# A change to a kernel

A Trainium2 kernel in raw Bass. Each change is traced through the code before it is run; then its result is given, and at the end why.

## The inputs

From the reference program:

~~~python
D_MODEL = 1024
BATCH = 1
SEQ = 512
DEPTH = 1
D_MIX = D_MODEL
MLSTM_WIDTH = D_MIX // 2
N_MLSTM_HEADS = 4
HEAD_DIM = MLSTM_WIDTH // N_MLSTM_HEADS
POOL_WIDTH = D_MIX - MLSTM_WIDTH
POOL_WINDOWS = (2, 4, 8, 16)
N_POOL_GROUPS = len(POOL_WINDOWS)
POOL_GROUP_DIM = POOL_WIDTH // N_POOL_GROUPS
CONV_WIDTH = 4
CHUNK = 64
D_FF = 2816
EPS = 1e-6
OFF_QK = 0
OFF_V = 2 * MLSTM_WIDTH
OFF_O = 3 * MLSTM_WIDTH
OFF_G = 4 * MLSTM_WIDTH
OFF_P = OFF_G + 2 * N_MLSTM_HEADS
D_IN_PROJ = OFF_P + POOL_WIDTH
kernel_name = "hymba_mlstm_pool_macaron"
_drawn_inputs = setup_inputs
def setup_inputs(seed: int = 0) -> dict:
    key = jax.random.key(seed)
    ks = jax.random.split(key, 24)
    nrm = lambda k, shape, scale: jax.random.normal(k, shape, jnp.float32) * scale
    gain = lambda k, shape: 1.0 + 0.1 * jax.random.normal(k, shape, jnp.float32)
    col_scale = jnp.ones((D_IN_PROJ,), jnp.float32).at[OFF_G:OFF_P].set(0.1)
    w_in = nrm(ks[5], (DEPTH, D_MODEL, D_IN_PROJ), D_MODEL ** -0.5) * col_scale
    b_i = nrm(ks[6], (DEPTH, N_MLSTM_HEADS), 0.1)
    b_f = jnp.linspace(3.0, 6.0, N_MLSTM_HEADS, dtype=jnp.float32)[None, :] + nrm(ks[7], (DEPTH, N_MLSTM_HEADS), 0.1)
    return {
        "x": nrm(ks[0], (BATCH, SEQ, D_MODEL), 1.0),
        "ffn1_norm": gain(ks[1], (DEPTH, D_MODEL)),
        "ffn1_w_gate": nrm(ks[2], (DEPTH, D_MODEL, D_FF), D_MODEL ** -0.5),
        "ffn1_w_up": nrm(ks[3], (DEPTH, D_MODEL, D_FF), D_MODEL ** -0.5),
        "ffn1_w_down": nrm(ks[4], (DEPTH, D_FF, D_MODEL), D_FF ** -0.5),
        "mix_norm": gain(ks[8], (DEPTH, D_MODEL)),
        "w_in": w_in,
        "b_gates": jnp.concatenate([b_i, b_f], axis=-1),
        "conv_w": nrm(ks[9], (DEPTH, CONV_WIDTH, 2 * MLSTM_WIDTH), CONV_WIDTH ** -0.5),
        "conv_b": nrm(ks[10], (DEPTH, 2 * MLSTM_WIDTH), 0.01),
        "mh_norm": gain(ks[11], (DEPTH, MLSTM_WIDTH)),
        "pool_w": nrm(ks[12], (DEPTH, N_POOL_GROUPS, POOL_GROUP_DIM, POOL_GROUP_DIM), POOL_GROUP_DIM ** -0.5),
        "pool_scale": gain(ks[13], (DEPTH, POOL_WIDTH)),
        "w_out": nrm(ks[14], (DEPTH, D_MIX, D_MODEL), D_MIX ** -0.5),
        "ffn2_norm": gain(ks[15], (DEPTH, D_MODEL)),
        "ffn2_w_gate": nrm(ks[16], (DEPTH, D_MODEL, D_FF), D_MODEL ** -0.5),
        "ffn2_w_up": nrm(ks[17], (DEPTH, D_MODEL, D_FF), D_MODEL ** -0.5),
        "ffn2_w_down": nrm(ks[18], (DEPTH, D_FF, D_MODEL), D_FF ** -0.5),
        "final_norm": gain(ks[19], (D_MODEL,)),
    }
def setup_inputs(seed=0):
    import zlib
    import numpy as np
    out = dict(_drawn_inputs(seed))
    spreads = {}
    factors = {'conv_b': 24.57}
    for name, (base, spread) in spreads.items():
        noise = np.random.default_rng([zlib.crc32(name.encode()), seed]).standard_normal(out[name].shape)
        drawn = base * np.exp(spread * noise) if base else spread * noise
        out[name] = __import__('jax').numpy.asarray(drawn.astype(out[name].dtype))
    for name, factor in factors.items():
        out[name] = (out[name] * factor).astype(out[name].dtype)
    return out
~~~

## The kernel

This version passes the check below. Parts that the changes do not touch are left out, as marked.

~~~python
from contextlib import ExitStack
import numpy as np
import concourse.bass as bass
from concourse import mybir
F32 = mybir.dt.float32
F32R = mybir.dt.float32r
I32 = mybir.dt.int32
ALU = mybir.AluOpType
ACT = mybir.ActivationFunctionType
P = 128
T = 512
D = 1024
KD = D // P
# ... lines 14 to 16 left out
TB = T // P
# ... lines 18 to 24 left out
UNIT = 8 * P
SLOTS = 4
RAWS = 2
DN_UNITS = 3
PLAIN = (4, 2)
NSP = (FB - PLAIN[0], FB - PLAIN[1])
SB = (0, NSP[0])
UPP1 = 0
DN1 = UPP1 + 2 * PLAIN[0]
MIX = DN1 + DN_UNITS * KD
QK_UNIT = [MIX + i for i in (1, 2, 3, 4, 6, 7, 9, 10)]
V_UNIT = [MIX + i for i in (5, 8, 11, 12)]
O_UNIT = MIX + 13
PL_UNIT = O_UNIT + HEADS
WO_UNIT = PL_UNIT + HEADS
UPP2 = WO_UNIT + KD
DN2 = UPP2 + 2 * PLAIN[1]
N_UNITS = DN2 + DN_UNITS * KD
SUP = (N_UNITS, N_UNITS + 2 * NSP[0])
AFTER = (DN1, DN2)
N_ROWS = N_UNITS + 2 * (NSP[0] + NSP[1])
PLAIN_BANKS = ((0, 1), (2, 3), (4, 5), (6, 1))
HALF = T // 2
KH = KD // 2
PLACE = {1: 0, 5: 1, 6: 2, 2: 3, 7: 4, 4: 5, 3: 7}
# ... lines 50 to 56 stand in the diff
MEAN_AT = (4, 5, 5, 3, 4)
V_GAIN = 0
V_CONVW = V_GAIN + 4 * KD
V_CONVB = V_CONVW + 4 * KD
V_MH = V_CONVB + KD
V_PSC = V_MH + HEADS
V_BG = V_PSC + HEADS
V_MEAN_D = V_BG + 1
V_MEAN_H = V_MEAN_D + 1
V_INV = V_MEAN_H + 1
N_VEC = V_INV + HEADS * MAXWIN
S_OFF = {0: 0, 1: 512, 3: 896, 2: 1024}
S_COLS = 1280
def build_layer(nc, weights, pool_w, x_t, vecs, consts, out):
    ctx = ExitStack()
    with ctx:
        def sb(name, shape, dt=F32):
            return ctx.enter_context(nc.sbuf_tensor(name, shape, dt))
        def sem(name):
            return ctx.enter_context(nc.semaphore(name))
        raw = sb("raw", [P, RAWS, UNIT])
        sums = sb("sums", [P, 4, T])
        w_hi = sb("w_hi", [P, SLOTS, UNIT], F32R)
        w_lo = sb("w_lo", [P, SLOTS, UNIT], F32R)
# ... lines 81 to 85 left out
        QK, VB, SC, PO, PW, NM, SEL = 0, 8, 12, 15, 17, 18, 19
        work = sb("work", [P, 5, T])
        rinv = sb("rinv", [P, T])
        vec = sb("vec", [P, N_VEC])
# ... lines 90 to 105 left out
        with ExitStack() as start_only:
            first4 = start_only.enter_context(nc.sbuf_tensor("first4", [P, KD, T], F32))
        arena = sb("arena", [P, 6, T])
        key_sum = sb("key_sum", [P, T])
        ps = ctx.enter_context(nc.psum_tensor("ps", [P, 8, T], F32))
# ... lines 111 to 120 left out
        ps_a = ps[:, 7, 0:HALF]
        ps_b = (ps[:, 4, 0:HALF], ps[:, 5, 0:HALF])
        ps_c = (ps[:, 6, 0:HALF], ps[:, 0, 0:HALF])
        XP = FB - KH
        sq, ssq = (work[:, 2], work[:, 3]), work[:, 4]
        zeros = sums[:, 0]
        probs = arena[:, 0:3].rearrange("p a n -> p (a n)")[:, 0:S_COLS]
        r_diag, t1, sqn = arena[:, 3], arena[:, 4], arena[:, 5]
        r_all = (work[:, 4], work[:, 3])
        gate_of = (work[:, 0], work[:, 1])
        pool_u = (work[:, 2], work[:, 0])
        pool_sums = ((work[:, 3], work[:, 4]), (arena[:, 0], arena[:, 1]))
        neg_m = (act_hi[0:HEADS, NM], act_lo[0:HEADS, NM])
        sel = act_hi[0:HEADS, SEL]
        p_hi = act_hi[:, SC:SC + 3].rearrange("p a n -> p (a n)")[:, 0:S_COLS]
        p_lo = act_lo[:, SC:SC + 3].rearrange("p a n -> p (a n)")[:, 0:S_COLS]
        ps_sc = ps[:, 2:5].rearrange("p a n -> p (a n)")[:, 0:S_COLS]
        ps_num, ps_col, ps_rep = ps[:, 5], ps[:, 6], ps[:, 7]
        qk_bank = (1, 4, 3)
        v_bank = (0, 7, 5, 6)
        r_bank = (2, 7, 7, 7)
        def proj_bank(i):
            return (1 + i) % 2
        raw_in = [sem(f"raw_in{i}") for i in range(RAWS)]
        x_in = [sem(f"x_in{i}") for i in range(KD)]
        first_in = [sem(f"first_in{i}") for i in range(KD)]
        vec_in, const_in, pw_in, stored = sem("vec_in"), sem("const_in"), sem("pw_in"), sem("stored")
        first_hi, first_lo = sem("first_hi"), sem("first_lo")
        early_hi, early_lo, half_used = sem("early_hi"), sem("early_lo"), sem("half_used")
        hi_made, lo_made, unit_used = sem("hi_made"), sem("lo_made"), sem("unit_used")
        x_new, xhi_made, xg_made = sem("x_new"), sem("xhi_made"), sem("xg_made")
        pool_sq = sem("pool_sq")
        sq_made, ssq_made, ssq_zero = sem("sq_made"), sem("ssq_made"), sem("ssq_zero")
        ms_made, rep_made, rinv_made = sem("ms_made"), sem("rep_made"), sem("rinv_made")
        col_step = sem("col_step")
        gate_scaled, silu_made = sem("gate_scaled"), sem("silu_made")
        prod_made, act_hi_made, act_made = sem("prod_made"), sem("act_hi_made"), sem("act_made")
        b1_made, t_step, t_hi_made, te_made, b11_made = sem("b1_made"), sem("t_step"), sem("t_hi_made"), sem("te_made"), sem("b11_made")
        blk_in = [sem(f"blk_in{i}") for i in range(4)]
        s_made = {i: sem(f"s{i}_made") for i in (1, 2, 3, 4)}
        f_hi = {i: sem(f"f_hi{i}") for i in PLACE}
        f_lo = {i: sem(f"f_lo{i}") for i in PLACE}
        p_done = {i: sem(f"p_done{i}") for i in PLACE}
        p1_copied, p5_copied, u2_copied = sem("p1_copied"), sem("p5_copied"), sem("u2_copied")
        c11_made, c12_made, c22_made = sem("c11_made"), sem("c12_made"), sem("c22_made")
        y_scaled = sem("y_scaled")
        u_made, conv0, conv_step, conv_done = sem("u_made"), sem("conv0"), sem("conv_step"), sem("conv_done")
        qk_silu, qk_hi_made, qk_made = sem("qk_silu"), sem("qk_hi_made"), sem("qk_made")
        g_dve, g_act, cm_made, cols_made = sem("g_dve"), sem("g_act"), sem("cm_made"), sem("cols_made")
        v_hi_made, v_made = sem("v_hi_made"), sem("v_made")
        o_scaled, o_made = sem("o_scaled"), sem("o_made")
        r_rep, r_copied, r_diag_made, e_made = sem("r_rep"), sem("r_copied"), sem("r_diag_made"), sem("e_made")
        sc_made, p_made, p_hi_made, p_split = sem("sc_made"), sem("p_made"), sem("p_hi_made"), sem("p_split")
        ks_step, ks_made = sem("ks_step"), sem("ks_made")
        num_made, sqn_made, t1_made, ms_h = sem("num_made"), sem("sqn_made"), sem("t1_made"), sem("ms_h")
        hcol_step, h_rep, hm_made = sem("hcol_step"), sem("h_rep"), sem("hm_made")
        mix_hi_made, mix_made = sem("mix_hi_made"), sem("mix_made")
        pu_made, win_step, pool_step, pool_done = sem("pu_made"), sem("win_step"), sem("pool_step"), sem("pool_done")
        pool_hi_made, pool_made, pm_made = sem("pool_hi_made"), sem("pool_made"), sem("pm_made")
        pw_hi_made, pw_made, pmx_hi, pmx_made = sem("pw_hi_made"), sem("pw_made"), sem("pmx_hi"), sem("pmx_made")
        zeros_made, y_made = sem("zeros_made"), sem("y_made")
        last_made, last_x, last_sq = sem("last_made"), sem("last_x"), sem("last_sq")
        gained, last_rinv, ya_made = sem("gained"), sem("last_rinv"), sem("ya_made")
        yb_made = sem("yb_made")
        block = ctx.enter_context(nc.Block())
        def scalar_of(col):
            return vec[:, col:col + 1]
        def f32(ap):
            return ap.bitcast(F32)
        def plain_x(k, part):
            spare, own = (act_hi, xg_hi) if part == 0 else (act_lo, xg_lo)
            return spare[:, XP + k] if k < KH else own[:, k]
        def factor(i, par, p):
            h = PLACE[i] + (par if i == 4 else 0)
            s = (AFTER[p] + h // 2) % SLOTS
            at = slice((h % 2) * T, (h % 2 + 1) * T)
            return w_hi[:, s, at], w_lo[:, s, at]
        def block_of(p, j):
            return raw[:, (AFTER[p] + j // 2) % RAWS, (j % 2) * T:(j % 2 + 1) * T]
        def first_w(tensor, k):
            return tensor[:, 0:SLOTS, k * P:(k + 1) * P]
        def loads_of(n):
            return n // RAWS - 1
        @block.sync
        def _(sp):
# ... lines 206 to 215 stand in the diff
                n = SUP[p] + 2 * s + j // 2
                at = slice((j % 2) * T, (j % 2 + 1) * T)
                sp.dma_start(block_of(p, j), weights[bass.ds(n, 1), :, at].rearrange("a p n -> p (a n)")
                             ).then_inc(blk_in[j], 16)
            def strassen_blocks(p):
                q = AFTER[p]
                sp.wait_ge(lo_made, q - 1)
                load_block(p, 0, 0)
                load_block(p, 0, 1)
                sp.wait_ge(lo_made, q)
                load_block(p, 0, 2)
                load_block(p, 0, 3)
                with sp.Fori(1, NSP[p]) as s:
                    sp.wait_ge(s_made[3], s + SB[p])
                    load_block(p, s, 2)
                    sp.wait_ge(f_lo[1], s + SB[p])
                    load_block(p, s, 0)
                    sp.wait_ge(f_lo[4], s + SB[p])
                    load_block(p, s, 3)
                    sp.wait_ge(f_lo[2], s + SB[p])
                    load_block(p, s, 1)
                sp.wait_ge(f_lo[1], SB[p] + NSP[p])
                sp.wait_ge(f_lo[2], SB[p] + NSP[p])
                load(q, q)
                sp.wait_ge(s_made[3], SB[p] + NSP[p])
                sp.wait_ge(f_lo[4], SB[p] + NSP[p])
                load(q + 1, q + 1)
            def units(first, end):
                loops = (end - first) // RAWS
                with sp.Fori(0, loops) as it:
                    for j in range(RAWS):
                        sp.wait_ge(lo_made, it * RAWS + (first + j - RAWS + 1))
                        load(it * RAWS + (first + j), first + j)
                for n in range(first + loops * RAWS, end):
                    sp.wait_ge(lo_made, n - RAWS + 1)
                    load(n, n)
            units(SLOTS + RAWS, DN1)
# ... lines 253 to 256 left out
            for a in range(2):
                at = slice(a * HALF, (a + 1) * HALF)
                for d, n in STORES:
                    if a == 1:
                        sp.wait_ge(y_made, d + n)
                    elif d < KH:
                        sp.wait_ge(yb_made, d + n)
                    else:
                        sp.wait_ge(ya_made, d + n - KH)
                    sp.dma_start(out[d * P:(d + n) * P, at].rearrange("(n p) t -> p n t", p=P),
                                 x[:, d:d + n, at]).then_inc(stored, 16)
            sp.wait_ge(stored, 2 * 16 * len(STORES))
        @block.tensor
        def _(pe):
            def three_passes(acc, hi, lo, m_hi, m_lo, first, last):
                pe.matmul(acc, hi, m_hi, start=first, stop=False)
                pe.matmul(acc, hi, m_lo, start=False, stop=False)
                return pe.matmul(acc, lo, m_hi, start=False, stop=last)
            def weight(n, tile):
                s = n % SLOTS
                return w_hi[:, s, tile * P:(tile + 1) * P], w_lo[:, s, tile * P:(tile + 1) * P]
            def column_block(n, seen, acc, before=None, m_hi=xg_hi, m_lo=xg_lo, plain=False, halves=False):
                if halves:
                    pe.wait_ge(early_lo, 1)
                else:
                    pe.wait_ge(lo_made, seen + 1)
                for k in range(KD):
                    if halves and k == KH:
                        pe.wait_ge(lo_made, seen + 1)
                    if before is not None:
                        before(k)
                    hi, lo = (plain_x(k, 0), plain_x(k, 1)) if plain else (m_hi[:, k], m_lo[:, k])
# ... lines 289 to 305 stand in the diff
                                   start=True, stop=True)
                return mm
            def mean_columns(stage):
                pe.wait_ge(ssq_made, KD * (stage + 1))
                for tb in range(TB):
                    mm = pe.matmul(ps_rep[:, tb:tb + 1], ssq[:, tb * P:(tb + 1) * P],
                                   scalar_of(V_MEAN_D), start=True, stop=True)
                mm.then_inc(ms_made, 1)
            def replicate(stage):
                pe.wait_ge(col_step, STEPS * (stage + 1))
                spread_columns(ps_rep, range(TB)).then_inc(rep_made, 1)
            def ffn_up(base, p, stage, mean_at, rep_at):
                def plain(f):
                    def before(unit):
                        def hook(k):
                            if unit == 0:
                                pe.wait_ge(xg_made, KD * stage + k + 1)
                            if (unit, k) == mean_at:
                                mean_columns(stage)
                            if (unit, k) == rep_at:
                                replicate(stage)
                        return hook
                    if f <= 1 and base == 0:
                        if f == 0:
                            first_units()
                        return
                    for i in range(2):
# ... lines 333 to 335 left out
                        column_block(n, n, ps[:, PLAIN_BANKS[f][i]], before(2 * f + i), plain=True, halves=n == SLOTS)
# ... lines 337 to 342 left out
                def product(i, s, par, acc, first=False):
                    pe.wait_ge(f_lo[i], s + (SB[p] + 1))
                    hi, lo = factor(i, par, p)
                    for k in range(KH):
                        at = slice(k * P, (k + 1) * P)
                        m_hi, m_lo = moving(i, k)
                        pe.matmul(acc, hi[:, at], m_hi, start=first and k == 0, stop=False, skip_group_check=True)
                        pe.matmul(acc, hi[:, at], m_lo, start=False, stop=False, skip_group_check=True)
                        mm = pe.matmul(acc, lo[:, at], m_hi, start=False, stop=k == KH - 1, skip_group_check=True)
                    mm.then_inc(p_done[i], 1)
# ... lines 353 to 392 left out
            def down_block(base, p, out_stage, d, j):
                acc = ps[:, 2 + j % 2]
                pe.wait_ge(ssq_made, d + (KD * (out_stage + 1) - 1))
                for f in range(FB):
# ... lines 397 to 401 left out
                    if f % KD == 0:
                        pe.wait_ge(lo_made, d * DN_UNITS + (base + f // KD + 1))
                    mm = three_passes(acc, *weight(n, f % KD), act_hi[:, f], act_lo[:, f],
                                      f == 0, f == FB - 1)
                    if f % KD == KD - 1 or f == FB - 1:
                        mm.then_inc(unit_used, 1)
# ... lines 408 to 411 left out
            def last_blocks():
                def mean_of_half(a):
                    for tb in range(2 * a, 2 * a + 2):
# ... lines 415 to 420 left out
                        mm = pe.matmul(ps_rep[:, tb:tb + 1], sq[1][:, at], scalar_of(V_MEAN_D), start=False, stop=True)
                    mm.then_inc(ms_made, 1)
                def spread_half(a):
                    pe.wait_ge(col_step, STEPS * (4 + a))
                    spread_columns(ps[:, 6], range(2 * a, 2 * a + 2)).then_inc(rep_made, 1)
# ... lines 426 to 429 left out
                for a in range(2):
                    at = slice(a * HALF, (a + 1) * HALF)
                    for f in range(FB):
                        n = base + f // KD
                        if a == 0 and f % KD == 0:
                            pe.wait_ge(lo_made, n + 1)
# ... lines 436 to 439 left out
                        mm = three_passes(ps[:, 3 + 2 * a, 0:HALF], *weight(n, f % KD), act_hi[:, f, at], act_lo[:, f, at],
                                          f == 0, f == FB - 1)
                    mm.then_inc(last_made, 1)
                mean_of_half(1)
                spread_half(1)
            def mixer():
                def spread(h):
                    bank = ps[:, r_bank[h]]
# ... lines 448 to 453 left out
                    for part in neg_m:
                        mm = pe.matmul(bank, sel[:, h * P:(h + 1) * P], part, start=part is neg_m[0],
                                       stop=part is neg_m[1])
                    mm.then_inc(r_rep, 1)
                def scores(h):
# ... lines 459 to 465 left out
                    for S in range(TB):
                        w = T - S * P
                        keys, queries = slice(S * P, (S + 1) * P), slice(S * P, T)
                        mm = three_passes(ps_sc[:, S_OFF[S]:S_OFF[S] + w],
# ... lines 470 to 472 left out
                    mm.then_inc(sc_made, 1)
                def values(h):
# ... lines 475 to 479 left out
                    for S in range(TB):
# ... lines 481 to 483 left out
                        three_passes(ps_num[:, S * P:T], act_hi[:, VB + S, v], act_lo[:, VB + S, v],
# ... lines 485 to 487 left out
                        mm = pe.matmul(ps_col[:, SUMW * S:SUMW * (S + 1)], key_sum[:, S * P:(S + 1) * P],
                                       ones[:, 0:SUMW], start=True, stop=True)
                    mm.then_inc(num_made, 1)
                def head_mean(h):
                    pe.wait_ge(sqn_made, h + 1)
                    pe.wait_ge(hcol_step, HSTEPS * h + 1)
                    for tb in range(TB):
                        mm = pe.matmul(ps_col[:, SUMW * TB + tb:SUMW * TB + tb + 1], sqn[:, tb * P:(tb + 1) * P],
                                       scalar_of(V_MEAN_H), start=True, stop=True)
                    mm.then_inc(ms_h, 1)
# ... lines 498 to 501 left out
                def proj(i, mean_of=None, rep_of=None):
# ... lines 503 to 517 left out
                    column_block(n, n, ps[:, proj_bank(i)], before)
                def pool_mix(i):
# ... lines 520 to 527 left out
                    three_passes(ps[:, 2 + i % 2], act_hi[:, PW, at], act_lo[:, PW, at],
                                 act_hi[:, PO + i % 2], act_lo[:, PO + i % 2], True, True).then_inc(pm_made, 1)
                pe.wait_ge(x_new, KD - 1)
                column_block(MIX, MIX, ps[:, 2], lambda k: pe.wait_ge(xg_made, KD + k + 1))
                mean_columns(1)
                for n in range(MIX + 1, O_UNIT):
                    if n in QK_UNIT:
# ... lines 535 to 537 left out
                        column_block(n, n, ps[:, qk_bank[i % 3]])
# ... lines 539 to 542 left out
                    pe.wait_ge(lo_made, n + 1)
                    for kk in range(2):
                        k = 2 * i + kk
                        wh = w_hi[:, n % SLOTS, kk * T:(kk + 1) * T]
                        wl = w_lo[:, n % SLOTS, kk * T:(kk + 1) * T]
                        for tb in range(TB):
                            xh = xg_hi[:, k, tb * P:(tb + 1) * P]
                            xl = xg_lo[:, k, tb * P:(tb + 1) * P]
                            mm = three_passes(ps[:, v_bank[tb]], xh, xl, wh, wl, k == 0, k == KD - 1)
                    mm.then_inc(unit_used, 1)
                    if i == 2:
                        pe.wait_ge(cm_made, 1)
                        pe.wait_ge(u_made, 6)
                        for what in range(2):
                            rows = arena[0:HEADS, 1 if what == 0 else 3]
                            for tb in range(TB):
                                at = 4 * (4 * what + tb)
                                mm = pe.transpose(ps[:, 3, at:at + 4], rows[:, tb * P:(tb + 1) * P],
                                                  ident[0:HEADS, 0:HEADS])
                        mm.then_inc(cols_made, 1)
# ... lines 563 to 581 left out
                def part(d, ks, first=False, last=False):
                    for k in ks:
                        if k >= HEADS:
                            pe.wait_ge(pmx_made, 2 * HEADS - k)
                        mm = three_passes(ps[:, 4 + d], *weight(WO_UNIT + d, k), act_hi[:, QK + k], act_lo[:, QK + k],
                                          first and k == ks[0], last and k == ks[-1])
                    if last:
                        mm.then_inc(unit_used, 1)
                pe.wait_ge(mix_made, HEADS)
                pe.wait_ge(lo_made, WO_UNIT + 1)
                part(0, (0, 1, 2, 3), first=True)
                pool_mix(2)
                part(0, (7, 6))
                pe.wait_ge(lo_made, WO_UNIT + 2)
                part(1, (0, 1, 2, 3, 7, 6), first=True)
                pool_mix(3)
                part(0, (5,))
                part(1, (5,))
                part(0, (4,), last=True)
                part(1, (4,), last=True)
                for d in range(2, KD):
                    n = WO_UNIT + d
                    if d >= 4:
                        pe.wait_ge(x_new, KD + d - 3)
                    column_block(n, n, ps[:, 4 + d % 4],
                                 m_hi=act_hi[:, QK:QK + KD], m_lo=act_lo[:, QK:QK + KD])
            pe.wait_ge(zeros_made, 1)
# ... lines 609 to 615 stand in the diff
            ffn_up(UPP2, 1, 2, (1, 2), (2, 0))
            ffn_down(DN2, 1, 2, KD // 4 - 1)
# ... lines 618 to 623 stand in the diff
                if not first:
                    act.wait_ge(unit_used, seen - (SLOTS - 1))
                act.activation(w_hi[:, k % SLOTS], raw[:, k % RAWS], ACT.Copy).then_inc(hi_made, 1)
            def prep_x(d, stage):
                if stage == 0:
                    act.wait_ge(x_in[d], 16)
                else:
                    act.wait_ge(x_new, KD * (stage - 1) + d + 1)
                if stage < 3:
                    hi = xg_hi[:, d] if stage == 1 else plain_x(d, 0)
                    act.activation(hi, x[:, d], ACT.Copy, scale=scalar_of(V_GAIN + stage * KD + d)
                                   ).then_inc(xhi_made, 1)
            def square_x(d, stage):
                n = KD * stage + d
                if n >= 2:
                    act.wait_ge(ssq_made, n - 1)
                act.activation(sq[n % 2], x[:, d], ACT.Square).then_inc(sq_made, 1)
            def terms_first(p, k):
                if k > 0:
                    act.wait_ge(t_step, 4 * (p * KH + k))
                act.activation(b1_sb, x[:, k], ACT.Copy, scale=scalar_of(V_GAIN + 2 * p * KD + k)).then_inc(b1_made, 1)
            def terms_hi(p, k):
                act.wait_ge(t_step, 4 * (p * KH + k) + 1)
                act.activation(xg_hi[:, k, HALF:T], tt[:, 0:HALF], ACT.Copy).then_inc(t_hi_made, 1)
                act.wait_ge(t_step, 4 * (p * KH + k) + 4)
                act.activation(xe_hi[:, :, k], tt[:, HALF:].rearrange("p (a n) -> p a n", n=HALF), ACT.Copy
                               ).then_inc(t_hi_made, 1)
            def own_block(p):
                act.wait_ge(xg_made, KD * 2 * p + KH)
                act.activation(xg_hi[:, 0:KH, 0:HALF], f32(act_hi[:, XP:FB, 0:HALF]), ACT.Copy).then_inc(b11_made, 1)
                act.activation(xg_lo[:, 0:KH, 0:HALF], f32(act_lo[:, XP:FB, 0:HALF]), ACT.Copy).then_inc(b11_made, 1)
            def ffn_up(base, p, stage):
                q = AFTER[p]
                def hi_of(i, s, par):
# ... lines 658 to 665 left out
                    act.activation(factor(i, par, p)[0], src, ACT.Copy).then_inc(f_hi[i], 1)
# ... lines 667 to 669 left out
                def act_high(f):
                    act.wait_ge(prod_made, f + (p * FB + 1))
                    hi = act_hi[:, bass.ds(f, 1)].rearrange("p a n -> p (a n)")
                    act.activation(hi, u_full, ACT.Copy).then_inc(act_hi_made, 1)
                def split_after(j):
# ... lines 675 to 680 left out
                    act.activation(w_hi[:, n % SLOTS], raw[:, n % RAWS], ACT.Copy).then_inc(hi_made, 1)
                def iteration(s, par, head=False, tail=False):
                    act.wait_ge(p_done[1], s + (SB[p] + 1))
                    act.activation(p1_sb[par], ps_b[par], ACT.Copy).then_inc(p1_copied, 1)
# ... lines 685 to 687 left out
                    act.activation(p5_sb[par], ps_c[par], ACT.Copy).then_inc(p5_copied, 1)
# ... lines 689 to 692 left out
                    if head:
                        act.wait_ge(unit_used, q - 1)
# ... lines 695 to 698 left out
                    act.activation(u2_sb[par], ps_b[par], ACT.Copy).then_inc(u2_copied, 1)
# ... lines 700 to 703 left out
                    if not tail:
                        if head:
                            act.wait_ge(unit_used, q)
# ... lines 707 to 718 left out
                if p == 0:
# ... lines 720 to 722 left out
                    act.activation(w_hi[:, 0, 0:T], raw[:, 0, 0:T], ACT.Copy).then_inc(early_hi, 1)
# ... lines 724 to 726 left out
                    act.wait_ge(unit_used, 1)
                    act.activation(w_hi[:, 0, T:], raw[:, 0, T:], ACT.Copy).then_inc(hi_made, 1)
# ... lines 729 to 741 left out
                    act.wait_ge(unit_used, q - 3)
# ... lines 743 to 745 left out
                else:
                    terms_hi(1, 3)
                    act.wait_ge(unit_used, q - 3)
# ... lines 749 to 751 left out
                act.wait_ge(unit_used, q - 2)
# ... lines 753 to 756 left out
                act.wait_ge(unit_used, q - 1)
# ... lines 758 to 772 left out
            def out_blocks(base, per, stage):
                for d in range(KD):
                    for i in range(per):
                        n = base + per * d + SLOTS + i
# ... lines 777 to 789 left out
                    if stage == 3:
                        act.wait_ge(sq_made, KD * stage + d - POOL_SQ + 1)
                        act.activation(x[:, d], x[:, d], ACT.Copy, scale=scalar_of(V_GAIN + 3 * KD + d)
                                       ).then_inc(gained, 1)
            def last_gains():
                for a in range(2):
                    at = slice(a * HALF, (a + 1) * HALF)
                    act.wait_ge(last_sq, a + 1)
                    act.activation(x[:, KD - 1, at], x[:, KD - 1, at], ACT.Copy,
                                   scale=scalar_of(V_GAIN + 4 * KD - 1)).then_inc(gained, 1)
            def mixer():
                nxt = [MIX + SLOTS]
# ... lines 802 to 808 left out
                act.activation(arena[fr, 1], arena[fr, 0], ACT.Abs, bias=vec[fr, V_BG:V_BG + 1]).then_inc(g_act, 1)
# ... lines 810 to 813 left out
                def finish_qk(i):
# ... lines 815 to 818 left out
                    act.activation(act_hi[:, QK + h + HEADS * is_k], work[:, 2 + i % 2], ACT.Copy,
                                   scale=K_SCALE if is_k else 1.0).then_inc(qk_hi_made, 1)
                def copy_r(h):
# ... lines 822 to 824 left out
                    act.activation(r_all[h % 2], ps[:, r_bank[h]], ACT.Copy).then_inc(r_copied, 1)
# ... lines 826 to 866 left out
                def probs_hi(h):
# ... lines 868 to 870 left out
                    act.activation(p_hi, probs, ACT.Copy).then_inc(p_hi_made, 1)
# ... lines 872 to 876 left out
                def mixed_hi(h):
                    act.wait_ge(hm_made, h + 1)
                    act.activation(act_hi[:, QK + h], t1, ACT.Copy).then_inc(mix_hi_made, 1)
                def pool_hi(i):
# ... lines 881 to 883 left out
                    act.activation(act_hi[:, PO + i % 2], pool_sums[i % 2][(HEADS - i) % 2], ACT.Copy).then_inc(pool_hi_made, 1)
                def pool_mixed_hi(i):
                    g = HEADS - 1 - i
                    act.wait_ge(pm_made, i + 1)
                    act.activation(act_hi[:, QK + HEADS + g], ps[:, 2 + i % 2], ACT.Copy,
                                   scale=scalar_of(V_PSC + g)).then_inc(pmx_hi, 1)
                weights_of(0)
                for tb in range(TB):
                    act.wait_ge(unit_used, V_UNIT[3] + 1)
                    act.activation(act_hi[:, VB + tb], ps[:, v_bank[tb]], ACT.Copy, scale=rcol[:, tb:tb + 1]
# ... lines 894 to 900 left out
                act.activation(act_hi[:, PW], arena[:, 4], ACT.Copy).then_inc(pw_hi_made, 1)
# ... lines 902 to 906 left out
                        probs_hi(h)
                        if h == 1:
                            split_next()
                    else:
                        square_num(0)
                    if 1 <= h < HEADS - 1:
                        weights_of(h + 1)
                    gate(h)
                    if h:
                        split_next()
                        mixed_hi(h - 1)
                        square_num(h)
                split_next()
                mixed_hi(HEADS - 1)
                split_next()
                pool_hi(0)
                split_next()
                pool_hi(1)
                pool_mixed_hi(0)
                pool_hi(2)
                split_next()
                pool_mixed_hi(1)
                pool_hi(3)
                pool_mixed_hi(2)
# ... lines 931 to 941 stand in the diff
            ffn_up(UPP1, 0, 0)
            out_blocks(DN1, DN_UNITS, 1)
            mixer()
            out_blocks(WO_UNIT, 1, 2)
            ffn_up(UPP2, 1, 2)
# ... lines 947 to 952 stand in the diff
                pool.wait_ge(x_in[d], 16)
                if d == 0:
                    pool.tensor_tensor(ssq, x[:, d], x[:, d], ALU.mult).then_inc(ssq_made, 1)
                    continue
                pool.tensor_tensor(sq[d % 2], x[:, d], x[:, d], ALU.mult).then_inc(pool_sq, 1)
                pool.wait_ge(pool_sq, d)
                pool.wait_ge(ssq_made, d)
                pool.tensor_tensor(ssq, ssq, sq[d % 2], ALU.add).then_inc(ssq_made, 1)
            pool.wait_ge(const_in, 16 * 3)
            pool.wait_ge(unit_used, DN1 + 1)
            pool.dma_start(arena[:, 4], pool_w).then_inc(pw_in, 16)
            for h in range(HEADS):
                pool.wait_ge(r_copied, h + 1)
                if h == 0:
                    pool.wait_ge(cols_made, 1)
                else:
                    pool.wait_ge(e_made, h)
                for S in range(TB):
                    at = slice(S * P, (S + 1) * P)
                    ins = pool.tensor_tensor(r_diag[:, at], r_all[h % 2][:, at], mask[:], ALU.add)
                ins.then_inc(r_diag_made, 1)
                pool.wait_ge(p_made, h + 1)
                if h >= 1:
                    pool.wait_ge(num_made, h)
# ... lines 977 to 1003 left out
        def _(dve):
            def split_lo(k, seen):
                dve.wait_ge(hi_made, seen + 1)
                dve.tensor_tensor(w_lo[:, k % SLOTS], raw[:, k % RAWS], f32(w_hi[:, k % SLOTS]),
                                  ALU.subtract).then_inc(lo_made, 1)
            def split_xg(d, stage):
                dve.wait_ge(xhi_made, KD * stage + d + 1)
                hi, lo = (xg_hi[:, d], xg_lo[:, d]) if stage == 1 else (plain_x(d, 0), plain_x(d, 1))
                dve.scalar_tensor_tensor(lo, x[:, d], scalar_of(V_GAIN + stage * KD + d),
                                         f32(hi), ALU.mult, ALU.subtract).then_inc(xg_made, 1)
# ... lines 1014 to 1076 left out
            def ffn_up(base, p, stage):
# ... lines 1078 to 1109 left out
                def plain_gate(f):
                    if f > 0:
                        dve.wait_ge(prod_made, p * FB + f)
                    dve.wait_ge(unit_used, base + 2 * f + 1)
                    dve.tensor_tensor(g_full, ps[:, PLAIN_BANKS[f][0]], rinv[:], ALU.mult).then_inc(gate_scaled, 1)
                def plain_product(f):
                    dve.wait_ge(silu_made, f + (p * FB + 1))
                    dve.wait_ge(unit_used, base + 2 * f + 2)
                    if f > 0:
                        dve.wait_ge(act_made, p * FB + f)
                    dve.tensor_tensor(u_full, ps[:, PLAIN_BANKS[f][1]], g_full, ALU.mult).then_inc(prod_made, 1)
# ... lines 1121 to 1172 left out
                if p == 0:
                    terms(0, 0)
                    dve.wait_ge(early_hi, 1)
                    dve.tensor_tensor(w_lo[:, 0, 0:T], raw[:, 0, 0:T], f32(w_hi[:, 0, 0:T]), ALU.subtract).then_inc(early_lo, 1)
                    inverse_rms(stage)
                    terms_lo(0, 0)
                    dve.wait_ge(hi_made, SLOTS + 1)
                    dve.tensor_tensor(w_lo[:, 0, T:], raw[:, 0, T:], f32(w_hi[:, 0, T:]), ALU.subtract).then_inc(lo_made, 1)
# ... lines 1181 to 1236 left out
            def out_blocks(base, per, stage, acc_of, scaled):
                for d in range(KD if stage < 3 else KD - 1):
                    n = base + per * d
                    for i in range(per - 1):
                        if n + SLOTS + i < N_UNITS:
                            split_lo(n + SLOTS + i, n + SLOTS + i)
                    dve.wait_ge(unit_used, n + per)
# ... lines 1244 to 1250 left out
                    if n + SLOTS + per - 1 < N_UNITS:
                        split_lo(n + SLOTS + per - 1, n + SLOTS + per - 1)
# ... lines 1253 to 1260 left out
            def mixer():
                nxt = [MIX + SLOTS]
# ... lines 1263 to 1270 left out
                def gates_in():
                    dve.tensor_tensor(arena[0:36, 0], ps[0:36, 2], rinv[0:36, :], ALU.mult).then_inc(g_dve, 1)
                    dve.wait_ge(g_dve, 1)
                    dve.tensor_scalar(lf[fr], gsc[fr], vec[fr, V_BG:V_BG + 1], 0.0, ALU.add, ALU.min).then_inc(g_dve, 1)
                    dve.tensor_scalar(gsc[R], gsc[R], vec[R, V_BG:V_BG + 1], None, ALU.add).then_inc(g_dve, 1)
# ... lines 1276 to 1314 left out
                for n in range(MIX + 1, V_UNIT[2]):
                    if n in QK_UNIT:
                        i = QK_UNIT.index(n)
                        dve.wait_ge(unit_used, n + 1)
                        dve.tensor_tensor(work[:, i % 2], ps[:, qk_bank[i % 3]], rinv[:], ALU.mult).then_inc(u_made, 1)
# ... lines 1320 to 1331 left out
                dve.tensor_copy(cols[:], ps[:, 3, 0:2 * TB * HEADS]).then_inc(cols_made, 1)
# ... lines 1333 to 1338 left out
                def gate(h):
                    dve.wait_ge(unit_used, O_UNIT + h + 1)
                    dve.tensor_tensor(gate_of[h % 2], ps[:, proj_bank(h)], rinv[:], ALU.mult).then_inc(o_scaled, 1)
# ... lines 1342 to 1384 left out
                def pool_in(i):
                    dve.wait_ge(unit_used, PL_UNIT + i + 1)
                    dve.tensor_tensor(pool_u[i % 2], ps[:, proj_bank(HEADS + i)], rinv[:], ALU.mult).then_inc(pu_made, 1)
                def pool_mean(i):
# ... lines 1389 to 1392 left out
                    inv = vec[:, V_INV + MAXWIN * g:V_INV + MAXWIN * (g + 1)]
# ... lines 1394 to 1404 left out
                def pool_mixed_lo(i):
                    g = HEADS - 1 - i
                    dve.wait_ge(pmx_hi, i + 1)
                    dve.scalar_tensor_tensor(act_lo[:, QK + HEADS + g], ps[:, 2 + i % 2], scalar_of(V_PSC + g),
# ... lines 1409 to 1411 left out
                for tb in range(TB):
                    dve.wait_ge(v_hi_made, tb + 1)
                    dve.scalar_tensor_tensor(act_lo[:, VB + tb], ps[:, v_bank[tb]], rcol[:, tb:tb + 1],
# ... lines 1415 to 1470 left out
                pool_mixed_lo(3)
                clear_squares(2)
                assert nxt[0] == WO_UNIT + SLOTS
            def last_block():
                d = KD - 1
                for a in range(2):
                    at = slice(a * HALF, (a + 1) * HALF)
                    dve.wait_ge(last_made, a + 1)
                    dve.tensor_tensor(work[:, 0, at], ps[:, 3 + 2 * a, 0:HALF], rinv[:, at], ALU.mult).then_inc(y_scaled, 1)
                    dve.wait_ge(y_scaled, 2 * KD + a)
                    dve.scalar_tensor_tensor(x[:, d, at], work[:, 0, at], 0.5, x[:, d, at],
                                             ALU.mult, ALU.add).then_inc(last_x, 1)
                    dve.wait_ge(last_x, a + 1)
                    if a == 0:
                        dve.wait_ge(ssq_made, 4 * KD - 2)
                    dve.tensor_tensor(sq[1][:, at], x[:, d, at], x[:, d, at], ALU.mult).then_inc(last_sq, 1)
                    inverse_rms(3 + a, slice(2 * a, 2 * a + 2))
                    dve.wait_ge(rep_made, 4 + a)
                    if a == 0:
                        dve.tensor_copy(rinv[:, at], ps[:, 6, at]).then_inc(last_rinv, 1)
                        for k in range(KH):
                            dve.wait_ge(gained, k + 1)
                            dve.tensor_tensor(x[:, k, at], x[:, k, at], ps[:, 6, at], ALU.mult).then_inc(yb_made, 1)
                for d in range(KD):
# ... lines 1495 to 1500 stand in the diff
                                  ALU.subtract).then_inc(first_lo if k < KD - SLOTS else lo_made, 1)
                if k == 0:
                    dve.wait_ge(vec_in, 16)
                split_xg(k, 0)
            dve.wait_ge(const_in, 16 * 3)
            for d in range(POOL_SQ, KD):
                add_square(d, 0)
            ffn_up(UPP1, 0, 0)
            out_blocks(DN1, DN_UNITS, 1, lambda d: ps[:, 2 + d % 2], True)
            mixer()
            out_blocks(WO_UNIT, 1, 2, lambda d: ps[:, 4 + d % 4], False)
            ffn_up(UPP2, 1, 2)
            out_blocks(DN2, DN_UNITS, 3, lambda d: ps[:, 2 + d % 2], True)
            last_block()
def _blocks(w):
    rows, cols = w.shape
    return w.reshape(rows // P, P, cols // P, P).transpose(2, 1, 0, 3).reshape(cols // P, P, rows)
def _blocks_by_k(units):
    n = len(units)
    by_k = units.reshape(n, P, KD, P).transpose(2, 1, 0, 3)
    return by_k.reshape(KD // 2, 2, P, n * P).transpose(0, 2, 1, 3).reshape(KD // 2, P, 2 * n * P)
def kernel(**inputs):
    import concourse.bacc as bacc
    from concourse.bass_utils import run_bass_kernel_spmd
    a = {k: np.asarray(v) for k, v in inputs.items()}
    def ffn(p, plain):
# ... lines 1527 to 1549 left out
    first = _blocks_by_k(plain1[:SLOTS])
    weights = np.concatenate([first, plain1[SLOTS:], down1, *mixer(), plain2, down2, rest1, rest2])
    assert weights.shape[0] == N_ROWS
    pool_w = a["pool_w"][0].transpose(1, 0, 2).reshape(P, HEADS * P)
    vecs = np.zeros((P, N_VEC), np.float32)
    def columns(at, v):
        vecs[:, at:at + v.size // P] = v.reshape(-1, P).T
    for i, g in enumerate((a["ffn1_norm"][0], a["mix_norm"][0], a["ffn2_norm"][0], a["final_norm"])):
        columns(V_GAIN + KD * i, g)
    vecs[:, V_CONVW:V_CONVB] = a["conv_w"][0].reshape(4, KD, P).transpose(2, 1, 0).reshape(P, 4 * KD)
# ... lines 1560 to 1562 left out
    vecs[0:HEADS, V_BG] = a["b_gates"][0, 0:HEADS]
    vecs[32:32 + HEADS, V_BG] = a["b_gates"][0, HEADS:]
    vecs[:, V_MEAN_D], vecs[:, V_MEAN_H] = 1.0 / D, 1.0 / P
    for g, win in enumerate(WINDOWS):
        at = V_INV + MAXWIN * g
        vecs[:, at:at + MAXWIN] = (1.0 / np.minimum(np.arange(1, MAXWIN + 1), win)).astype(np.float32)
    causal = np.arange(P)[:, None] <= np.arange(P)[None, :]
    consts = np.stack([np.eye(P), np.ones((P, P)), np.where(causal, 0.0, -1e30)]).astype(np.float32)
    arrays = {"weights": weights, "pool_w": pool_w, "x_t": a["x"][0].T, "vecs": vecs, "consts": consts}
# ... lines 1572 to 1578 left out
~~~

## The check

Each version is built for the chip and then run in the instruction-level simulator with its race detector on. The run must end, and the outputs must be finite and agree with the reference within bounds. A version can fail by a data race, a semaphore race, a deadlock, NaN or inf, wrong values, a read of memory that it has not written, or a refusal by the build. The simulator fills memory that was never written with NaN and refuses most reads of bytes that still belong to an earlier tile. The race detector takes semaphore waits and drains, with what follows from them, as order. Queue order serves between TensorE's matmuls and transposes, except in the row-tile case below; on another engine it does not order a compute instruction's write after an earlier compute instruction's read, whatever the distance. It also counts as data races, when nothing orders them, two engines on one PSUM bank and 32-partition quadrant, reads included; two matmuls from different row tiles of one tiling mode into one bank and quadrant; and two Pool instructions in which different Q7 cores both read or both write the same 16 partitions, the cores being counted from each operand's start partition. A wait on an engine's compute instruction covers its earlier compute instructions. Most reads of SBUF or PSUM bytes last written under another tensor's name are refused, padding included.

## Change 1, to the kernel above

~~~diff
--- before.py
+++ after.py
@@ -50,7 +50,7 @@
 T_OF = {7: 0, 6: 1, 4: 2}
 STORES = ((0, 2), (2, 2), (4, 2), (6, 1), (7, 1))
 POOL_SQ = 4
-WARMUPS = 5
+WARMUPS = 4
 SUMW = 64
 STEPS = 10
 HSTEPS = STEPS + 3
@@ -206,10 +206,12 @@
             def load(n, k):
                 sp.dma_start(raw[:, k % RAWS], weights[bass.ds(n, 1)].rearrange("a p n -> p (a n)")
                              ).then_inc(raw_in[k % RAWS], 16)
-            sp.dma_start(vec[:], vecs).then_inc(vec_in, 16)
             for k in range(KD):
+                if k == 0:
+                    sp.dma_start(x[:, k], x_t[k * P:(k + 1) * P]).then_inc(x_in[k], 16)
                 sp.dma_start(first4[:, k], weights[k // 2, :, (k % 2) * T:(k % 2 + 1) * T]).then_inc(first_in[k], 16)
-                sp.dma_start(x[:, k], x_t[k * P:(k + 1) * P]).then_inc(x_in[k], 16)
+                if k > 0:
+                    sp.dma_start(x[:, k], x_t[k * P:(k + 1) * P]).then_inc(x_in[k], 16)
             load(SLOTS, SLOTS)
             load(SLOTS + 1, SLOTS + 1)
             def load_block(p, s, j):
@@ -289,17 +291,31 @@
                     mm = three_passes(acc, *weight(n, k), hi, lo, k == 0, k == KD - 1)
                 mm.then_inc(unit_used, 1)
             def first_units():
-                for k in range(KD):
+                def acc(n):
+                    return ps[:, n]
+                for k in range(KD - 1):
+                    pe.wait_ge(xhi_made, k + 1)
+                    pe.wait_ge(*((first_hi, k + 1) if k < KD - SLOTS else (hi_made, k - KD + SLOTS + 1)))
+                    for n in range(SLOTS):
+                        pe.matmul(acc(n), weight(n, k)[0], plain_x(k, 0), start=k == 0, stop=False)
+                    pe.wait_ge(*((first_lo, k + 1) if k < KD - SLOTS else (lo_made, k - KD + SLOTS + 1)))
+                    for n in range(SLOTS):
+                        pe.matmul(acc(n), weight(n, k)[1], plain_x(k, 0), start=False, stop=False)
                     pe.wait_ge(xg_made, k + 1)
-                    pe.wait_ge(*((first_lo, k + 1) if k < KD - SLOTS else (lo_made, k - KD + SLOTS + 1)))
-                    if k == 6:
-                        mean_columns(0)
                     for n in range(SLOTS):
-                        mm = three_passes(ps[:, n], *weight(n, k), plain_x(k, 0), plain_x(k, 1), k == 0, k == KD - 1)
+                        mm = pe.matmul(acc(n), weight(n, k)[0], plain_x(k, 1), start=False, stop=False)
                         if k == KH - 1 and n == 0:
                             mm.then_inc(half_used, 1)
-                        if k == KD - 1:
-                            mm.then_inc(unit_used, 1)
+                    if k == 0:
+                        pe.wait_ge(const_in, 16 * 3)
+                    if k == KD - 2:
+                        mean_columns(0)
+                for k in range(KD - 1, KD):
+                    pe.wait_ge(xg_made, k + 1)
+                    pe.wait_ge(lo_made, k - KD + SLOTS + 1)
+                    for n in range(SLOTS):
+                        mm = three_passes(acc(n), *weight(n, k), plain_x(k, 0), plain_x(k, 1), False, True)
+                        mm.then_inc(unit_used, 1)
             def spread_columns(dst, blocks):
                 for tb in blocks:
                     mm = pe.matmul(dst[:, tb * P:(tb + 1) * P], ycol[:, tb:tb + 1].broadcast_to([P, P]), ident[:],
@@ -609,7 +625,6 @@
             for _ in range(WARMUPS):
                 pe.matmul(ps_rep[:, 0:HALF], zeros[:, 0:P], zeros[:, 0:HALF], start=True, stop=True)
             pe.wait_ge(vec_in, 16)
-            pe.wait_ge(const_in, 16 * 3)
             ffn_up(UPP1, 0, 0, None, (4, 1))
             ffn_down(DN1, 0, 0, KD // 4)
             mixer()
@@ -618,6 +633,7 @@
             last_blocks()
         @block.scalar
         def _(act):
+            act.dma_start(vec[:], vecs).then_inc(vec_in, 16)
             act.preload_act_table_set("silu_and_others")
             def split_hi(k, seen, loads, first=False):
                 act.wait_ge(raw_in[k % RAWS], loads * 16)
@@ -931,11 +947,12 @@
                 pool_mixed_hi(3)
                 assert nxt[0] == WO_UNIT + SLOTS
             for k in range(KD):
-                act.wait_ge(first_in[k], 16)
-                act.activation(first_w(w_hi, k), first4[:, k].rearrange("p (a n) -> p a n", n=P), ACT.Copy
-                               ).then_inc(first_hi if k < KD - SLOTS else hi_made, 1)
                 if k == 0:
                     act.wait_ge(vec_in, 16)
+                else:
+                    act.wait_ge(first_in[k], 16)
+                    act.activation(first_w(w_hi, k), first4[:, k].rearrange("p (a n) -> p a n", n=P), ACT.Copy
+                                   ).then_inc(first_hi if k < KD - SLOTS else hi_made, 1)
                 prep_x(k, 0)
             for d in range(POOL_SQ, KD):
                 square_x(d, 0)
@@ -947,6 +964,7 @@
             out_blocks(DN2, DN_UNITS, 3)
         @block.gpsimd
         def _(pool):
+            pool.wait_ge(x_in[0], 16)
             for i, t in enumerate((ident, ones, mask)):
                 pool.dma_start(t[:], consts[i]).then_inc(const_in, 16)
             for d in range(POOL_SQ):
@@ -1495,6 +1513,8 @@
                     dve.wait_ge(gained, d + 1 if d < KD - 1 else KD + 1)
                     dve.tensor_tensor(x[:, d, at], x[:, d, at], ps[:, 6, at], ALU.mult).then_inc(y_made, 1)
             dve.memset(zeros, 0.0).then_inc(zeros_made, 1)
+            dve.wait_ge(first_in[0], 16)
+            dve.tensor_copy(first_w(w_hi, 0), first4[:, 0].rearrange("p (a n) -> p a n", n=P)).then_inc(first_hi, 1)
             for k in range(KD):
                 dve.wait_ge(*((first_hi, k + 1) if k < KD - SLOTS else (hi_made, k - KD + SLOTS + 1)))
                 dve.tensor_tensor(first_w(w_lo, k), first4[:, k].rearrange("p (a n) -> p a n", n=P), f32(first_w(w_hi, k)),
~~~

### Trace

1. Hunks in order, contents only.
 - `WARMUPS` 5 to 4: zero matmuls into `ps_rep` (bank 7).
 - Sync: the `vec` load leaves this queue, and `x[:, 0]` is loaded before `first4[:, 0]`. Semaphores `x_in[0]`, `first_in[0]`.
 - `first_units`: for k = 0 to 6 the three passes are grouped by pass over banks 0 to 3. New waits on `xhi_made`, `first_hi`/`hi_made`. `const_in` is waited after k = 0, and `mean_columns(0)` follows k = 6. k = 7 stays in `three_passes`.
 - PE prologue: the `const_in` wait is removed.
 - Scalar: `vec` is loaded from its queue, incrementing `vec_in`.
 - Scalar loop: at k = 0 the weight activation and its `first_in[0]` wait are gone. k = 1 to 7 keep them.
 - Pool: waits `x_in[0]` before the constant loads.
 - Vector: waits `first_in[0]`, then `tensor_copy` into `first_w(w_hi, 0)`, incrementing `first_hi`.

2. Warmups. They read `zeros`, which is `sums[:, 0]`, after `pe.wait_ge(zeros_made, 1)`. The count changes nothing that later code waits on, because these matmuls increment no semaphore. Bank 7 is next written on PE by `mean_columns(0)` with `start=True`. Closed.

3. Loads. Is every reader of `vec` still behind `vec_in`? Scalar waits `vec_in` at k = 0 before `prep_x(0, 0)`. Vector waits it at k = 0 before `split_xg(0, 0)`. PE waits it after the warmups and before `mean_columns(0)` reads `scalar_of(V_MEAN_D)`. One DMA gives 16 and every wait asks 16. The `x` and `first4` loads have one semaphore per k, so swapping the two k = 0 loads mixes no counts. Closed.

4. Constants. `const_in` reaches 48 after three DMAs, and the waits ask `16 * 3`. Pool now waits `x_in[0]`, which the sync queue raises without needing anything from Pool. PE uses `ident` in `spread_columns`, later than the new wait after k = 0. No cycle. Closed.

5. PE accumulation. For k = 0, `start=k == 0` is on the first matmul of each of banks 0, 1, 2, 3, and the later passes use `start=False`. The four groups are in four separate banks, so one group's start does not clear another's written bits; the Trainium skill's PSUM page limits the clear to one 2 KiB bank. At k = 3 all groups continue. At k = 7 `three_passes(..., False, True)` ends each group, and each of the four increments `unit_used` once, as before. `mean_columns(0)` writes bank 7 only.

6. `half_used`. It now sits on the third pass of n = 0 at k = 3. Could slot 0, columns 0 to 511, be rewritten by `w_hi[:, 0, 0:T]` while PE still needs it? Slot 0 is n = 0's weight, and columns 0:T are its k = 0 to 3. The hi pass and lo pass for k = 3, n = 0 come earlier in the PE order, and the third pass is the incrementing matmul. It is the last read of that half. The waiter's line is left out, but the increment covers at least what it covered before. Closed.

7. Could `mean_columns(0)` after k = 6 deadlock? It needs `ssq_made` at 8. Pool gives 4, and Vector's `add_square` for d = 4 to 7 runs after its k loop, whose printed waits are on `first_hi`, `hi_made`, `vec_in` and `xhi_made`. None of these comes from PE. `square_x` on Scalar waits on `ssq_made` only. No cycle in the printed lines.

8. `xhi_made`. Scalar alone increments it, in `prep_x`. `pe.wait_ge(xhi_made, k + 1)` for k = 0 is 1, for k = 6 is 7. It orders the hi operand `plain_x(k, 0)`. The lo operand waits `xg_made` k + 1. Closed.

9. Vector copy operands. `first4` is F32 in SBUF and `w_hi` is F32R in SBUF, with shapes [P, 4, 128] on both sides. Vector already writes F32R `w_lo` through `tensor_tensor`. `first_in[0]` at 16 orders the `first4` read after its DMA. Legal and written.

10. `first_hi`. Who increments it, and can each wait be met in only one way? Vector: `dve.tensor_copy(first_w(w_hi, 0), ...).then_inc(first_hi, 1)`. Scalar: `.then_inc(first_hi if k < KD - SLOTS else hi_made, 1)` for k = 1, 2, 3, since KD - SLOTS = 4. The total is 4, so no wait starves: the values 1 to 4 are all reached and `hi_made` still gets 4 from k = 4 to 7.
 Before the change all four increments came from Scalar, whose queue the Trainium skill's PSUM page states to be strict FIFO, so value 1 meant k = 0. Now value 1 may be either Vector's k = 0 or Scalar's k = 1.

11. Is Scalar's k = 1 increment ordered after Vector's copy? Scalar's path: `wait_ge(vec_in, 16)`, `wait_ge(x_in[0], 16)` inside `prep_x`, the hi activation of x, then `wait_ge(first_in[1], 16)` and the k = 1 weight activation. Nothing there waits on `first_hi`, `first_lo`, `xg_made` or any other Vector semaphore. Vector's path to the copy is `memset` and `first_in[0]`. The sync queue issues `first4[:, 0]` before `first4[:, 1]`, but the Trainium skill's DMA page says completion is not ordered that way; even if it were, it would not order Vector's copy before Scalar's activation. The two increments are unordered.

12. Consequences at value 1. On PE, k = 0: `pe.wait_ge(first_hi, 1)` followed by `pe.matmul(acc(n), weight(n, 0)[0], ...)` reads columns 0 to 127 of `w_hi`. If Scalar's k = 1 increment met the wait, columns 0 to 127 need not be written. The other wait there, `xhi_made` ≥ 1, says nothing about Vector.
 On Vector, k = 0: `dve.wait_ge(first_hi, 1)` and then the subtract reads `f32(first_w(w_hi, 0))`, just written by its own copy. If Scalar's increment met it, nothing holds the subtract for the copy's data, and the Trainium skill's VectorE page says queue position does not make a same-engine read-after-write safe.

13. Waits at the other values. `first_hi` ≥ 2 needs the Vector increment plus Scalar's k = 1, or Scalar's k = 1 and k = 2 without Vector's. PE reaches k = 1 only after `first_lo` ≥ 1 for k = 0, and that follows Vector's copy in its queue, so later values are less exposed. That does not help the value-1 waits, which come first.

14. Weighing. The counts balance, so there is no hang, and the usual timing probably still produces right numbers, with Vector's copy being early. The fault that does not depend on timing is that one counter takes increments from two unordered engines while PE and Vector wait for value 1. The unordered `w_hi` accesses are its consequence, a possible data race, but the ambiguous wait is met first. The forecast is a semaphore race on `first_hi`.

Verdict before the run: it fails with a semaphore race (chance of passing: 4 in 100).

### Result

The version failed with a semaphore race.

~~~text
SemaphoreRace: Activation (I-3454) increments semaphore 122:first_hi from 1 to 2 and is not ordered after DVE (I-4662)'s wait for it >= 1, which can be met by DVE (I-4660) (incremented it to 1) and also by this update: on hardware the wait may pass after either.
~~~

## Trying a fix

Steps 10 and 11 found this fault: Activation I-3454 is Scalar's weight activation at k = 1, DVE I-4660 is the `tensor_copy`, and DVE I-4662 is the k = 0 subtract behind `first_hi` >= 1. Scalar's first increment needs an order after Vector's.

~~~diff
--- before.py
+++ after.py
@@ -952,4 +952,6 @@
                 else:
                     act.wait_ge(first_in[k], 16)
+                    if k == 1:
+                        act.wait_ge(first_hi, 1)
                     act.activation(first_w(w_hi, k), first4[:, k].rearrange("p (a n) -> p a n", n=P), ACT.Copy
                                    ).then_inc(first_hi if k < KD - SLOTS else hi_made, 1)
~~~

Scalar's first increment now follows Vector's, the increment that both waits for 1 count, so values 1 to 4 stand for k = 0 to 3 on PE and Vector alike. The total stays 4. Vector's copy needs only its memset and `first_in[0]`, so the new wait closes no cycle. What remains is a second fault in the regrouped PE passes or in lines left out; the printed waits show none. Chance of passing: 91 in 100.

The patched version passed the check.

The run confirms that this order on `first_hi` was enough in the simulator; the patched version was not run on a chip. The patch cures the fault. It gives up an overlap: Scalar's k = 1 activation waits for Vector's copy, although the two write different columns of `w_hi`. Ordering the increment is one cure; a separate count for the copy, with the waits renumbered to match, would remove the ambiguity without that wait.

## Why change 1 failed

For `first_hi`, where each increment is 1, an increment that a wait does not count must be ordered after that wait, or after the increments that it counts. The message reports a case with neither order. Before the change Scalar made all four `first_hi` increments, one after another, and that order protected every value. A chip could be harmed: PE or the subtract could read `w_hi` before the copy lands. That was not tried on a chip.

The trace in hindsight. Steps 10 and 11 decided it and hold: they list both producers of `first_hi` and show that Scalar's k = 1 path never waited on Vector. The result settles step 14's choice between the semaphore race and the data race as first report. The data race of step 12 was not reported separately; in the patched version a count of 1 can come only from the copy, so the reads behind it are ordered too. Step 6 rested partly on a left-out waiter, and step 14's remark that timing probably gives right numbers was a guess. The patched version keeps the regrouped PE passes, the moved loads and the four warmups, and no doubt closed in steps 2 to 9 reopened in the simulator.

To carry over. When one of several increments of a counting semaphore moves to another engine, list every producer and check, for each wait value, that each increment which the wait does not count is ordered after the wait or after the increments that it counts; a balanced total does not show this.
